# A change to a kernel

A Trainium2 kernel in raw Bass. Each change is traced through the code before it is run; then its result is given, and at the end why.

## The inputs

From the reference program:

~~~python
D_MODEL = 1024
BATCH = 1
SEQ = 256
DEPTH = 2
CTX_LEN = 256
GRID_W = 64
MIX_WIDTH = D_MODEL
A_WIDTH = MIX_WIDTH // 2
A_GROUPS = 4
A_GROUP_CH = A_WIDTH // A_GROUPS
A_CHUNK = 128
NA_HEADS = 8
NA_HEAD_DIM = (MIX_WIDTH - A_WIDTH) // NA_HEADS
NA_WIDTH = NA_HEADS * NA_HEAD_DIM
NA_WIN_ROWS = 8
NA_WIN_COLS = 16
O_NA_Q = 2 * A_WIDTH
O_NA_K = O_NA_Q + NA_WIDTH
O_NA_V = O_NA_K + NA_WIDTH
AB_IN_WIDTH = O_NA_V + NA_WIDTH
FN_WIDTH = MIX_WIDTH // 2
FN_GROUPS = 4
FN_GROUP_CH = FN_WIDTH // FN_GROUPS
GLA_HEADS = 4
GLA_VAL_WIDTH = MIX_WIDTH - FN_WIDTH
GLA_KEY_WIDTH = GLA_VAL_WIDTH // 2
GLA_DK = GLA_KEY_WIDTH // GLA_HEADS
GLA_DV = GLA_VAL_WIDTH // GLA_HEADS
GLA_LOW_RANK = 16
GLA_GATE_TEMP = 16.0
GLA_CHUNK = 64
O_Q = FN_WIDTH
O_K = O_Q + GLA_KEY_WIDTH
O_V = O_K + GLA_KEY_WIDTH
O_G = O_V + GLA_VAL_WIDTH
O_A = O_G + GLA_VAL_WIDTH
CD_IN_WIDTH = O_A + 2 * GLA_LOW_RANK
FFN_HIDDEN = -(-8 * D_MODEL // (3 * 256)) * 256
ROPE_BASE = 10000.0
RMS_EPS = 1e-6
def setup_inputs(seed=0):
    out = dict(first_inputs(seed))
    for name, value in second_inputs(seed + 1).items():
        if name != "x":
            out[name + "_2"] = value
    return out
def setup_inputs(seed=0):
    import zlib
    import numpy as np
    out = dict(_drawn_inputs(seed))
    spreads = {}
    factors = {'ab_sgu_norm_w': 4.17,
     'ab_sgu_b': 4.471,
     'ab_rel_bias': 4.228,
     'cd_decay_b_fwd': 5.575,
     'cd_decay_b_bwd': 6.329,
     'cd_head_norm_w': 4.107,
     'ev_ckv_gain_2': 6.802,
     'ev_sinks_2': 52.553,
     'od_pe_k_2': 37.632,
     'od_pe_v_2': 4.453}
    for name, (base, spread) in spreads.items():
        noise = np.random.default_rng([zlib.crc32(name.encode()), seed]).standard_normal(out[name].shape)
        drawn = base * np.exp(spread * noise) if base else spread * noise
        out[name] = jnp.asarray(drawn.astype(out[name].dtype))
    for name, factor in factors.items():
        out[name] = (out[name] * factor).astype(out[name].dtype)
    return out
~~~

## The kernel

This version passes the check below. Parts that the changes do not touch are left out, as marked.

~~~python
from contextlib import ExitStack
import math
import numpy as np
import concourse.bass as bass
from concourse import mybir
F32 = mybir.dt.float32
U32 = mybir.dt.uint32
F32R = mybir.dt.float32r
ALU = mybir.AluOpType
ACT = mybir.ActivationFunctionType
AX_X = mybir.AxisListType.X
P = 128
D = 1024
DC = D // P
SEQ = 256
CTX = 256
TT = SEQ + CTX
# ... lines 18 to 21 left out
NEG = -1e30
# ... lines 23 to 25 left out
TILES = 16
SLOT = TILES * P
RING = 6
# ... lines 29 to 44 left out
N_SMALL = _at
N_EARLY = COL["final_norm_w"][0]
ARENA = 25440
PASSES = 2
# ... lines 49 to 60 stand in the diff
FFN_AT = [SLOTS_ADA + 10 + 4]
FFN_AT.append(FFN_AT[0] + SLOTS_FFN + 8 + 4 + 4)
FFN_AT.append(FFN_AT[1] + SLOTS_FFN + 8 + 4 + 4 + 4)
HIGH_AHEAD, LOW_AHEAD = 3, 2
N_SLOTS = SLOTS_ADA + 10 + 4 + SLOTS_FFN + 8 + 4 + SLOTS_FFN + 8 + 4 + 8 + SLOTS_FFN + 7 + 4 + 4 + 8 + SLOTS_MOE
class Tally:
    def __init__(self):
        self.count, self.per, self.i = {}, {}, None
    def up(self, name, n=1):
        self.count[name] = self.count.get(name, 0) + n
        v = self.count[name]
        return v + self.i * self.per[name] if self.i is not None and name in self.per else v
    def enter(self, i, per):
        self.i, self.per, self.before = i, per, dict(self.count)
# ... lines 75 to 80 left out
def build(nc, stream, ada_stream, c_rows, small, x_t, ctx_t, mem_t, ab_bias, sgu, t5_bias, band_bias, cmp_bias, out):
    with ExitStack() as ctx:
        def sb(name, cols, dt=F32):
            return ctx.enter_context(nc.sbuf_tensor(name, [P, cols], dt))
        sems = {}
        def sem(name):
            if name not in sems:
                sems[name] = ctx.enter_context(nc.semaphore(name))
            return sems[name]
        with ExitStack() as plain:
            ring, hs, arena = (plain.enter_context(nc.sbuf_tensor(name, [P, cols], F32)) for name, cols in (
# ... lines 92 to 94 left out
        ring_part, hs_part = sb("ring_part", RING * SLOT, F32R), sb("h_part", DC * TT, F32R)
        arena_part = sb("arena_part", ARENA, F32R)
        xs = sb("x_stream", DC * TT)
        consts = sb("consts", N_SMALL)
        mod = sb("mod", 2 * 48 * 2)
        mod_scale = sb("mod_scale", 2 * 2 * DC * 2)
        silu_c = sb("silu_c", 2 * DC)
        rstd = sb("rstd", TT)
# ... lines 103 to 105 left out
        PS = [ctx.enter_context(nc.psum_tensor(f"bank{i}", [P, 512], F32)) for i in range(BANKS)]
        xv = xs[:, :].rearrange("p (c t) -> p c t", c=DC)
        hv = hs[:, :].rearrange("p (c t) -> p c t", c=DC)
        h_part = hs_part[:, :].rearrange("p (c t) -> p c t", c=DC)
        modv = mod[:, :].rearrange("p (l n s) -> p l n s", l=2, n=48)
# ... lines 111 to 116 left out
        def area(at, cols, pattern=None, **dims):
            assert at + cols <= ARENA, (at, cols)
            v = arena[:, at:at + cols]
            return v.rearrange(pattern, **dims) if pattern else v
        def part_area(at, cols, pattern=None, **dims):
            v = arena_part[:, at:at + cols]
            return v.rearrange(pattern, **dims) if pattern else v
        def shift(l, m, c, s):
            return modv[:, l, 24 * m + c, s:s + 1]
        def gain(l, m, c, s):
            return modv[:, l, 24 * m + 16 + c, s:s + 1]
        T5, BAND, CMPB = ARENA - 6656, ARENA - 2560, ARENA - 512
# ... lines 129 to 132 left out
        AT = T5 - 3 * STEP - 2048 - 1024 - 144
        pt_buf = [area(AT + 3 * STEP + 512 * i, 512) for i in range(4)]
        pt_cmp = [[area(AT + 3 * STEP + 2048 + 512 * t + 256 * u, 256) for u in range(2)] for t in range(2)]
        att_stats = area(AT + 3 * STEP + 3072, 144, "p (i k n) -> p i k n", i=3, k=3)
# ... lines 137 to 145 stand in the diff
        qT = area(4096, 2048, "p (c t) -> p c t", c=4)
# ... lines 147 to 156 stand in the diff
        act_high = part_area(6144, 2048, "p (f t) -> p f t", f=FB)
        down_acc = area(8192, 4096, "p (c t) -> p c t", c=DC)
        silu_buf = [area(12288 + 512 * i, 512) for i in range(2)]
        slot_high = [part_area(13312 + SLOT * i, SLOT) for i in range(2)]
        GA = 0
        def ga(cols, pattern=None, **dims):
# ... lines 163 to 252 left out
        def full(b):
            return sem(f"bank_full{b}")
        def free(b):
            return sem(f"bank_free{b}")
# ... lines 257 to 270 left out
            def next_bank(self):
                b = self.round % BANKS
                self.round += 1
                return self.fill(b)
# ... lines 275 to 291 left out
            def emptied(self):
                return self._nth(self.turn - 1)
            def filled(self):
                return self._nth(self.turn - 1) + 1
            def freed(self, turn):
                return free(self._turn(turn)[0]), self._nth(turn) + 1
# ... lines 298 to 347 left out
        def products(book, w, n_out, rhs, cols, kc=DC, ready=None):
# ... lines 349 to 361 left out
                            m.then_inc(sem("slots_used"), 1)
# ... lines 363 to 371 left out
                        m.then_inc(sem("slots_used"), 1)
                m.then_inc(full(b), 1)
        def token_products(book, w, lhs, tiles, n=2, cols=512):
            parts = w.slots(n)
            per = SLOT // cols
            for t in range(tiles):
                b = book.next_bank()
                book.eng.wait_ge(free(b), book.emptied())
                for k in range(DC):
                    s, j = k // per, k % per
                    m = nc.tensor.matmul(PS[b][:, 0:cols], lhs(k, t), parts[s][:, j * cols:(j + 1) * cols],
                                         start=k == 0, stop=k == DC - 1)
                    if j == 0 and ((s == 0 and t == 0) or (s > 0 and t == tiles - 1)):
                        m.then_inc(sem("slots_used"), 1)
                m.then_inc(full(b), 1)
        def sum_pe(book, name, at, cols, chunks=DC):
            b = book.next_bank()
            book.eng.wait_ge(free(b), book.emptied())
            for c in range(chunks):
                if name:
                    book.eng.wait_ge(sem(name), book.up(name))
                m = nc.tensor.matmul(PS[b][:, 0:cols], ones, at(c), start=c == 0, stop=c == chunks - 1)
            m.then_inc(full(b), 1)
        def root_act(book, cols, eps_at, n=D, to=None):
# ... lines 396 to 398 left out
            nc.scalar.activation(to, PS[b][:, 0:cols], ACT.Sqrt, bias=small_at("eps")[:, eps_at:eps_at + 1],
                                 scale=1.0 / n).then_inc(free(b), 1)
        def root_dve(book, cols, to=None):
            to = rstd[:, 0:cols] if to is None else to
            book.turn += 1
# ... lines 404 to 413 stand in the diff
            for c in range(DC):
                for s in range(sides):
                    t = slice(SEQ * s, SEQ * (s + 1))
                    book.eng.wait_ge(sem("scaled"), book.up("scaled"))
                    nc.scalar.activation(hv[:, c, t], hv[:, c, t], ACT.Identity, bias=shift(l, m, c, s))\
                        .then_inc(sem("h_ready"), 1)
        def rms_dve(book, l, m, sides, rooted=False):
            if not rooted:
                root_dve(book, SEQ * sides)
            for c in range(DC):
                for s in range(sides):
                    t = slice(SEQ * s, SEQ * (s + 1))
                    nc.vector.scalar_tensor_tensor(hv[:, c, t], xv[:, c, t], scalev[:, l, m, c, s:s + 1],
                                                   rstd[:, t], ALU.mult, ALU.mult).then_inc(sem("scaled"), 1)
        def residual_dve(book, l, m, sides, between=None):
            for c in range(DC):
                b = book.next_bank()
                book.eng.wait_ge(full(b), book.filled())
                for s in range(sides):
                    t = slice(SEQ * s, SEQ * (s + 1))
                    last = nc.vector.scalar_tensor_tensor(xv[:, c, t], PS[b][:, t], gain(l, m, c, s), xv[:, c, t],
                                                          ALU.mult, ALU.add)
                last.then_inc(free(b), 1)
                if between:
                    between(c)
# ... lines 439 to 447 left out
        def ln_act(book, n):
# ... lines 449 to 453 left out
                nc.scalar.activation(sqv[:, c, X2], xv[:, c, X2], ACT.Square).then_inc(sem("squared"), 1)
            root_act(book, SEQ, 1)
            for c in range(DC):
                book.eng.wait_ge(sem("scaled"), book.up("scaled"))
                nc.scalar.activation(xv[:, c, X2], xv[:, c, X2], ACT.Identity,
                                     bias=small_at("ln_b")[:, n * DC + c:n * DC + c + 1]).then_inc(sem("ln_ready"), 1)
        def ln_residual_dve(book, between=None):
# ... lines 461 to 467 left out
        def round_dve(book, high, value):
            nc.vector.tensor_copy(high, value).then_inc(sem("rounded"), 1)
            book.eng.wait_ge(sem("rounded"), book.up("rounded"))
        def low_dve(low, value, high):
            return nc.vector.tensor_tensor(low, value, high.bitcast(F32), ALU.subtract)
        def split_slot(book, n, i, used=None, per=RING):
            if used is not None:
                book.eng.wait_ge(sem("slots_used"), used if i is None else used + i * per)
            landed = 16 * (n // RING + 1)
            book.eng.wait_ge(sem(f"slot_landed{n % RING}"), landed if i is None else landed + i * (16 * per // RING))
# ... lines 478 to 494 stand in the diff
                    if c < DC:
                        nc.vector.scalar_tensor_tensor(hv[:, c, t], xv[:, c, t], scalev[:, l, m, c, s:s + 1],
                                                       rstd[:, t], ALU.mult, ALU.mult).then_inc(sem("scaled"), 1)
                for s in range(sides):
                    t = slice(SEQ * s, SEQ * (s + 1))
                    if c:
# ... lines 501 to 507 stand in the diff
            b = book.next_bank()
            book.eng.wait_ge(full(b), book.filled())
            nc.scalar.activation(mean[:, :], PS[b][:, X2], ACT.Identity, scale=1.0 / D).then_inc(free(b), 1)
            for c in range(DC):
                book.eng.wait_ge(sem("centred"), book.up("centred"))
                nc.scalar.activation(sqv[:, c, X2], xv[:, c, X2], ACT.Square).then_inc(sem("squared"), 1)
            root_act(book, SEQ, 1)
            biases = [small_at("ln_b")[:, n * DC + c:n * DC + c + 1] for c in range(DC)]
            for c in range(DC):
                book.eng.wait_ge(sem("scaled"), book.up("scaled"))
                nc.scalar.activation(in_high[:, c, X2], xv[:, c, X2], ACT.Identity, bias=biases[c])                    .then_inc(sem("in_high"), 1)
            for c in range(DC):
                book.eng.wait_ge(sem("in_split"), book.up("in_split"))
                nc.scalar.activation(xv[:, c, X2], xv[:, c, X2], ACT.Identity, bias=biases[c])                    .then_inc(sem("ln_ready"), 1)
        def ln_dve(book, n, split=False):
            book.turn += 1
            book.eng.wait_ge(*book.freed(book.turn - 1))
            for c in range(DC):
                nc.vector.tensor_tensor(xv[:, c, X2], xv[:, c, X2], mean[:, :], ALU.subtract)                    .then_inc(sem("centred"), 1)
            book.up("centred", DC)
            root_dve(book, SEQ)
            for c in range(DC + split):
                if c < DC:
                    nc.vector.scalar_tensor_tensor(xv[:, c, X2], xv[:, c, X2],
                                                   small_at("ln_g")[:, n * DC + c:n * DC + c + 1], rstd[:, X2],
                                                   ALU.mult, ALU.mult).then_inc(sem("scaled"), 1)
                if c and split:
                    book.eng.wait_ge(sem("in_high"), book.up("in_high"))
# ... lines 536 to 554 stand in the diff
                for _ in range(2):
                    pair.append(book.next_bank())
                    book.eng.wait_ge(free(pair[-1]), book.emptied())
                for k in range(DC):
                    book.eng.wait_ge(sem("in_split"), book.up("in_split"))
# ... lines 560 to 590 left out
        def ffn_block_dve(book, cols, nf, n, i, ahead, between=None):
# ... lines 592 to 619 left out
        def ffn_pe(book, w, low, cols):
# ... lines 621 to 628 left out
            ffn_block_pe(book, w, low, cols, FFN_REST)
        def ffn_act(book, cols):
            with nc.scalar.Fori(0, FFN_LOOPS) as i:
                book.enter(i, 16, {})
# ... lines 633 to 639 stand in the diff
                if c == 1:
# ... lines 641 to 647 stand in the diff
            with nc.vector.Fori(0, FFN_LOOPS) as i:
                book.enter(i, 16, {"rounded": FB + SLOTS_BLOCK})
                ffn_block_dve(book, cols, FB, FFN_AT[j], i, SLOTS_BLOCK + 2, in_loop)
# ... lines 651 to 668 left out
        def score_at(n, cols, skip=0):
# ... lines 670 to 678 left out
        def attention_pe(book, steps):
            turned, outs = {}, []
# ... lines 681 to 836 left out
        def step(a, units, n, seg, scale, outs, extra=0, gate=None, mask=None, sink=None, joint=False, keep=None,
                 halves=True, copy_dve=False):
# ... lines 839 to 992 left out
        def _(pe):
# ... lines 994 to 998 left out
            def h_ready(sides):
                def ready(k):
                    pe.wait_ge(sem("h_ready"), bk.up("h_ready", sides))
                return ready
# ... lines 1003 to 1005 left out
            def out_products(mixed, sides, outs, kc=DC):
                for taken in outs:
                    pe.wait_ge(*bk.freed(taken))
                products(bk, w, DC, lambda k: mixed(k), SEQ * sides, kc)
# ... lines 1010 to 1018 left out
                        m.then_inc(sem("slots_used"), 1)
# ... lines 1020 to 1023 left out
            for c in range(DC):
                pe.wait_ge(sem("squared"), bk.up("squared"))
# ... lines 1026 to 1032 left out
            for n in range(TILES):
                columns, rows = PS[b][:, 2 * n:2 * n + 2], ada_row[0:2, n * P:(n + 1) * P]
                if n == 0:
                    nc.tensor.matmul(columns, rows, ident[0:2, 0:2], start=True, stop=True)
# ... lines 1037 to 1046 stand in the diff
                b = bk.next_bank()
                pe.wait_ge(free(b), bk.emptied())
                for t in range(4):
                    m = nc.tensor.matmul(PS[b][:, t * P:(t + 1) * P], v_tok[:, t, g * P:(g + 1) * P], sgu_w[:, g, :],
                                         start=True, stop=True)
# ... lines 1052 to 1061 stand in the diff
            marks["cd_normed"] = bk.count["h_ready"]
            products(bk, w, 2, h_x, SEQ)
            products(bk, w, 2, h_all, TT)
            products(bk, w, 4, h_x, SEQ)
# ... lines 1066 to 1068 left out
            low = small_at("w_lowrank", "p (c n) -> p c n", c=DC)
# ... lines 1070 to 1266 left out
                        m.then_inc(sem("slots_used"), 1)
# ... lines 1268 to 1357 left out
                            m.then_inc(sem("slots_used"), 1)
# ... lines 1359 to 1388 left out
                                m.then_inc(sem("slots_used"), 1)
# ... lines 1390 to 1423 left out
        def _(act):
            bk = Book(act)
            def to(dst, func=ACT.Copy, rows=slice(0, P), cols=TT, scale=1.0):
                b = bk.next_bank()
                act.wait_ge(full(b), bk.filled())
                nc.scalar.activation(dst, PS[b][rows, 0:cols], func, scale=scale).then_inc(free(b), 1)
            act.wait_ge(sem("small_landed"), 16)
            nc.scalar.activation(silu_c[:, :], small_at("c2"), ACT.Silu).then_inc(sem("silu_c_ready"), 1)
            act.wait_ge(sem("x_landed"), 32)
            squares_act(bk, TT, lambda c: None)
            root_act(bk, TT, 0)
            b = bk.next_bank()
            act.wait_ge(full(b), bk.filled())
            for j in range(4):
# ... lines 1438 to 1461 stand in the diff
                act.wait_ge(sem("act_step"), bk.up("act_step"))
            nc.scalar.activation(stats[:, 20:24], stats[:, 16:20], ACT.Sqrt, bias=small_at("eps")[:, 0:1],
# ... lines 1464 to 1478 stand in the diff
            for g in range(4):
# ... lines 1480 to 1565 left out
            def cross(n):
# ... lines 1567 to 1569 left out
                bk.turn += DC
                if n == 1:
                    ln_act_split(bk, n)
                else:
                    ln_act(bk, n)
            bk.up("in_split", 2 * DC)
            cross(1)
            ffn_act(bk, SEQ)
            ln_act(bk, 2)
            for c in range(8):
# ... lines 1580 to 1598 left out
            def split_high(n, i=None):
# ... lines 1600 to 1602 left out
                where, high = moe_slot(n)
# ... lines 1604 to 1660 left out
        def _(dve):
            bk = Book(dve)
            def to(dst, rows=slice(0, P), cols=TT):
                b = bk.next_bank()
                dve.wait_ge(full(b), bk.filled())
                nc.vector.tensor_copy(dst, PS[b][rows, 0:cols]).then_inc(free(b), 1)
# ... lines 1667 to 1672 left out
                                               nw[:, l, :, 0:sides], ALU.add, ALU.mult).then_inc(sem("mod_ready"), 1)
                dve.wait_ge(sem("mod_ready"), 2 * l + m + 1)
            def with_bias(values, biases):
                nc.vector.tensor_tensor(values, values, biases, ALU.add).then_inc(sem("dve_step"), 1)
                dve.wait_ge(sem("dve_step"), bk.up("dve_step"))
            ada_bv = ada_b.rearrange("p (l n s) -> p l n s", l=2, n=48)
            def ada_chunk(chunk, rows, junk, l, n, sides):
                if sides == 2:
                    if bk.count.get("junk_written"):
                        dve.wait_ge(sem("junk_written"), bk.count["junk_written"])
                    bk.up("junk_written")
                    nc.vector.scalar_tensor_tensor(junk, chunk, 1.0, rows[:, 1, :], ALU.mult, ALU.mult,
                                                   accum_out=modv[:, l, n, 1:2]).then_inc(sem("junk_written"), 1)
                nc.vector.scalar_tensor_tensor(chunk, chunk, 1.0, rows[:, 0, :], ALU.mult, ALU.mult,
                                               accum_out=modv[:, l, n, 0:1]).then_inc(sem("chunk_used"), 1)
            def first_chunks(begin, end):
                for k in range(begin, end):
                    l, n = ADA_FIRST[k]
                    dve.wait_ge(sem(f"chunk_landed{k % FIRST_RING}"), 16 * (k // FIRST_RING + 1))
                    ada_chunk(chunks_first[k % FIRST_RING], rows_first, junk_first, l, n, 2)
            def late_chunk(k):
                l, n = (ADA_OUT + ADA_LOOP + ADA_REST)[k]
                dve.wait_ge(sem(f"late_landed{k % LATE_RING}"), 16 * (k // LATE_RING + 1))
                ada_chunk(chunks_late[k % LATE_RING], rows_late, junk_late, l, n, 2 if n < 16 else 1)
# ... lines 1697 to 1699 left out
            dve.wait_ge(full(b), bk.filled())
            nc.vector.tensor_tensor(mod[:, 0:32], PS[b][:, 0:32], ada_b[:, 0:32], ALU.add).then_inc(free(b), 1)
# ... lines 1702 to 1724 stand in the diff
            for g in range(4):
                b = bk.next_bank()
                dve.wait_ge(full(b), bk.filled())
                in4 = PS[b][:, :].rearrange("p (t q) -> p t q", t=4)
                nc.vector.scalar_tensor_tensor(
                    gate_tmp.rearrange("p (t q) -> p t q", t=4), in4, small_at("sgu_norm_w")[:, g:g + 1],
                    sgu_b[:, g:g + 1, :].broadcast_to([P, 4, P]), ALU.mult, ALU.add).then_inc(free(b), 1)
# ... lines 1732 to 1746 stand in the diff
                    for s in range(sides):
                        t = slice(SEQ * s, SEQ * (s + 1))
                        ins = nc.vector.scalar_tensor_tensor(xv[:, c, t], down_acc[:, c, t], gain(l, 1, c, s),
# ... lines 1750 to 1771 stand in the diff
            bk.turn += 4 + 2 + 2 + 4
            for t in range(4):
                to(v_gla[:, t, :])
            to(lowT[0:32, :], rows=slice(0, 32))
# ... lines 1776 to 2109 left out
            acc_residual(moe_acc)
            ln_dve(bk, 5)
# ... lines 2112 to 2138 stand in the diff
                    .then_inc(sem(f"late_landed{k % LATE_RING}"), 16)
            pool.wait_ge(sem("h_ready"), marks["cd_normed"])
            pool.dma_start(xv[:, :, SEQ:TT], mem_t.rearrange("p (c t) -> p c t", c=DC)).then_inc(sem("mem_landed"), 16)
            for taken in marks["cd_done"]:
                pool.wait_ge(*taken)
            pool.dma_start(area(T5, 4096), t5_bias).then_inc(sem("bias_landed"), 16)
# ... lines 2145 to 2152 left out
        def _(sp):
            def load(n, i=None, per=0, at=None):
                v = n - RING + 2
                if i is not None:
                    v = v + i * per
                if n >= RING:
                    sp.wait_ge(sem("slots_used"), v)
# ... lines 2160 to 2165 stand in the diff
            groups = before // RING
            with nc.sync.Fori(0, groups - 1) as i:
                for n in range(RING, 2 * RING):
                    load(n, i, RING, at=n + i * RING)
# ... lines 2170 to 2174 left out
            sp.wait_ge(sem("passes_known"), 1)
# ... lines 2176 to 2193 left out
        f, before = slice(512 * b, 512 * b + 512), slice(512 * b - 512, 512 * b)
# ... lines 2195 to 2280 left out
    for name, (at, w) in COL.items():
# ... lines 2282 to 2285 left out
    c_rows = np.broadcast_to(np.concatenate([i["c"][0], i["c_ctx"]])[None, :], (P, 2 * D))
# ... lines 2287 to 2289 left out
    tiles = [_by_row(i["ada_w"][0][:, 0:2048]), _by_column(w[:, 0:512]), _by_row(w[:, 512:1024]),
             _by_column(w[:, 1024:2048]), _by_row(w[:, 2048:2560])]
# ... lines 2292 to 2322 left out
    flat, at = stream.transpose(0, 2, 1, 3), 0
# ... lines 2324 to 2333 left out
    ab_bias = np.where(ok, rb, np.float32(NEG)).reshape(8, 2, P, SEQ).transpose(2, 0, 1, 3).reshape(P, -1)
    sgu = np.concatenate([i["ab_sgu_w"][0].transpose(2, 0, 1).reshape(P, -1),
                          np.broadcast_to(i["ab_sgu_b"][0].reshape(1, -1), (P, 512))], 1)
# ... lines 2337 to 2348 left out
def kernel(**inputs):
# ... lines 2350 to 2354 left out
    for name, a in zip(_NAMES, arrays):
        given[f"in_{name}"] = a
        args.append(nc.dram_tensor(f"in_{name}", a.shape, F32, kind="ExternalInput").ap())
# ... lines 2358 to 2361 left out
~~~

## The check

Each version is built for the chip and then run in the instruction-level simulator with its race detector on. The run must end, and the outputs must be finite and agree with the reference within bounds. A version can fail by a data race, a semaphore race, a deadlock, NaN or inf, wrong values, a read of memory that it has not written, or a refusal by the build. The simulator fills memory that was never written with NaN and refuses most reads of bytes that still belong to an earlier tile.

## Change 1, to the kernel above

~~~diff
--- before.py
+++ after.py
@@ -49,12 +49,15 @@
 MB = FE // P // FB
 LN_EVENTS = 6 * DC
 SLOTS_ADA = 16 * DC // TILES
-ADA_FIRST = [(0, n) for n in range(16, 48)]
-ADA_OUT = [(1, n) for n in range(12)]
-ADA_LOOP = [(1, n) for n in range(16, 46)]
-ADA_REST = [(1, n) for n in (12, 13, 14, 15, 46, 47)]
+ADA_FIRST = [(0, n) for n in range(16, 40)]
+ADA_OUT = [(1, n) for n in range(7, 15)]
+LOOP_TWO, LOOP_ONE = 3, 6
+ADA_LOOP = [divmod(40 + LOOP_TWO * i + j, 48) if j < LOOP_TWO else (1, 16 + LOOP_ONE * i + j - LOOP_TWO)
+            for i in range(5) for j in range(LOOP_TWO + LOOP_ONE)]
+ADA_REST = [(1, n) for n in (15, 46, 47)]
 ADA_CHUNKS = ADA_FIRST + ADA_OUT + ADA_LOOP + ADA_REST
-FIRST_RING, LATE_RING = 4, 3
+FIRST_RING, LATE_RING = 3, 3
+AB_AT = SLOTS_ADA
 SLOTS_FFN = FC * 3 * DC // TILES
 SLOTS_MOE = EXPERTS * (FE // P) * 3 * DC // TILES
 SLOTS_EXPERT = SLOTS_MOE // EXPERTS
@@ -137,9 +140,9 @@
         sqv = area(0, DC * TT, "p (c t) -> p c t", c=DC)
         ada_row = area(4096, 2048)
         CHUNK = 1024
-        rows_first, rows_late = (area(at, 2048, "p (s k) -> p s k", s=2) for at in (11264, 17920))
-        junk_first, junk_late = area(13312, CHUNK), area(19968, CHUNK)
-        chunks_first = [area(14336 + CHUNK * i, CHUNK) for i in range(FIRST_RING)]
+        rows_first, rows_late = (area(at, 2048, "p (s k) -> p s k", s=2) for at in (20320, 17920))
+        junk_first, junk_late = area(10240, CHUNK), area(19968, CHUNK)
+        chunks_first = [area(22368 + CHUNK * i, CHUNK) for i in range(FIRST_RING)]
         chunks_late = [area(20992 + CHUNK * i, CHUNK) for i in range(LATE_RING)]
         uT = area(0, 2048, "p (g t) -> p g t", g=4)
         v_tok = area(2048, 2048, "p (t c) -> p t c", t=4)
@@ -147,10 +150,16 @@
         kT = area(6144, 2048, "p (c t) -> p c t", c=4)
         v_att = area(8192, 2048, "p (t c) -> p t c", t=4)
         gate_tmp = area(10240, 512)
-        v_junk = area(10752, 512)
-        ab_biasv = area(T5, 4096, "p (h q k) -> p h q k", h=8, q=2)
-        sgu_w = area(T5 + 4096, 512, "p (g q) -> p g q", g=4)
-        sgu_b = area(T5 + 4608, 512, "p (g q) -> p g q", g=4)
+        v_junk = rstd[:, :]
+        AB_BIAS = ARENA - 5120
+        ab_biasv = area(AB_BIAS, 4096, "p (h q k) -> p h q k", h=8, q=2)
+        sgu_w = area(AB_BIAS + 4096, 512, "p (g q) -> p g q", g=4)
+        sgu_b = area(AB_BIAS + 4608, 512, "p (g q) -> p g q", g=4)
+        ab_high = part_area(11264, 4096, "p (c t) -> p c t", c=DC)
+        mixed_high = part_area(4096, 4096, "p (c t) -> p c t", c=DC)
+        ab_slot_high = [part_area(15360 + SLOT * i, SLOT) for i in range(2)]
+        out_slot_high = [part_area(SLOT * i, SLOT) for i in range(2)]
+        sq_out = area(8192, DC * TT, "p (c t) -> p c t", c=DC)
         in_high = part_area(0, 4096, "p (c t) -> p c t", c=DC)
         act_buf = area(17408, 512)
         act_low = part_area(4096, 2048, "p (f t) -> p f t", f=FB)
@@ -404,10 +413,11 @@
             book.eng.wait_ge(*book.freed(book.turn - 1))
             nc.vector.reciprocal(to, to).then_inc(sem("dve_step"), 1)
             book.eng.wait_ge(sem("dve_step"), book.up("dve_step"))
-        def squares_act(book, cols, ready):
+        def squares_act(book, cols, ready, sq=None):
+            sq = sqv if sq is None else sq
             for c in range(DC):
                 ready(c)
-                nc.scalar.activation(sqv[:, c, 0:cols], xv[:, c, 0:cols], ACT.Square).then_inc(sem("squared"), 1)
+                nc.scalar.activation(sq[:, c, 0:cols], xv[:, c, 0:cols], ACT.Square).then_inc(sem("squared"), 1)
         def rms_act(book, l, m, sides, ready):
             squares_act(book, SEQ * sides, ready)
             root_act(book, SEQ * sides, 0)
@@ -478,17 +488,31 @@
             at, high = slice(n % RING * SLOT, (n % RING + 1) * SLOT), slot_high[n % 2]
             round_dve(book, high, ring[:, at])
             low_dve(ring_part[:, at], ring[:, at], high).then_inc(sem("slot_split"), 1)
-        def rms_split_act(book, l, m, sides, ready):
-            squares_act(book, SEQ * sides, ready)
+        def slot_high_act(book, n, highs, fresh=False):
+            if not fresh:
+                book.eng.wait_ge(sem("slots_used"), n)
+            book.eng.wait_ge(sem(f"slot_landed{n % RING}"), 16 * (n // RING + 1))
+            nc.scalar.activation(highs[n % 2], ring[:, n % RING * SLOT:(n % RING + 1) * SLOT], ACT.Copy)\
+                .then_inc(sem("slot_rounded"), 1)
+        def slot_low_dve(book, n, highs):
+            at = slice(n % RING * SLOT, (n % RING + 1) * SLOT)
+            book.eng.wait_ge(sem("slot_rounded"), book.up("slot_rounded"))
+            low_dve(ring_part[:, at], ring[:, at], highs[n % 2]).then_inc(sem("slot_split"), 1)
+        def rms_split_act(book, l, m, sides, ready, sq=None):
+            squares_act(book, SEQ * sides, ready, sq)
             root_act(book, SEQ * sides, 0)
+            shift_high_act(book, l, m, sides, in_high)
+        def shift_high_act(book, l, m, sides, high):
             for c in range(DC):
                 for s in range(sides):
                     t = slice(SEQ * s, SEQ * (s + 1))
                     book.eng.wait_ge(sem("scaled"), book.up("scaled"))
-                    nc.scalar.activation(in_high[:, c, t], hv[:, c, t], ACT.Identity, bias=shift(l, m, c, s))\
+                    nc.scalar.activation(high[:, c, t], hv[:, c, t], ACT.Identity, bias=shift(l, m, c, s))\
                         .then_inc(sem("in_high"), 1)
-        def rms_split_dve(book, l, m, sides):
-            root_dve(book, SEQ * sides)
+        def rms_split_dve(book, l, m, sides, high=None, rooted=False):
+            high = in_high if high is None else high
+            if not rooted:
+                root_dve(book, SEQ * sides)
             for c in range(DC + 1):
                 for s in range(sides):
                     t = slice(SEQ * s, SEQ * (s + 1))
@@ -501,7 +525,7 @@
                         book.eng.wait_ge(sem("in_high"), book.up("in_high"))
                         ins = nc.vector.scalar_tensor_tensor(h_part[:, c - 1, t], hv[:, c - 1, t],
                                                              shift(l, m, c - 1, s),
-                                                             in_high[:, c - 1, t].bitcast(F32), ALU.add, ALU.subtract)
+                                                             high[:, c - 1, t].bitcast(F32), ALU.add, ALU.subtract)
                 if c:
                     ins.then_inc(sem("in_split"), 1)
         def ln_act_split(book, n):
@@ -536,19 +560,64 @@
                     nc.vector.scalar_tensor_tensor(h_part[:, c - 1, X2], xv[:, c - 1, X2],
                                                    small_at("ln_b")[:, n * DC + c - 1:n * DC + c],
                                                    in_high[:, c - 1, X2].bitcast(F32), ALU.add, ALU.subtract)                        .then_inc(sem("in_split"), 1)
-        def split_product(book, w, out_ap, high, low, start, stop, tile=None):
+        def split_product(book, w, out_ap, high, low, start, stop, tile=None, highs=None):
             first = w.t % TILES == 0 if tile is None else tile == 0
             if first:
                 book.eng.wait_ge(sem("slot_split"), book.up("slot_split"))
             n, at = w.t // TILES, (w.t % TILES if tile is None else tile) * P
             w.t += tile is None
-            w_high = slot_high[n % 2][:, at:at + P]
+            w_high = (highs or slot_high)[n % 2][:, at:at + P]
             w_low = ring_part[:, n % RING * SLOT + at:n % RING * SLOT + at + P]
             m = nc.tensor.matmul(out_ap, w_high, high, start=start, stop=False)
             if first:
                 m.then_inc(sem("slots_used"), 1)
             nc.tensor.matmul(out_ap, w_high, low, start=False, stop=False)
             return nc.tensor.matmul(out_ap, w_low, high, start=False, stop=stop)
+        def split_products(book, w, n_out, high, low, cols, highs, ready="in_split"):
+            pair = []
+            for n in range(2):
+                pair.append(book.next_bank())
+                book.eng.wait_ge(free(pair[-1]), book.emptied())
+            for k in range(DC):
+                book.eng.wait_ge(sem(ready), book.up(ready))
+                for n, b in enumerate(pair):
+                    m = split_product(book, w, PS[b][:, 0:cols], high[:, k, 0:cols], low[:, k, 0:cols],
+                                      k == 0, k == DC - 1, tile=n * DC + k, highs=highs)
+                    if k == DC - 1:
+                        m.then_inc(full(b), 1)
+            w.t += TILES
+            more_split_products(book, w, n_out - 2, high, low, cols, highs)
+        def more_split_products(book, w, n_out, high, low, cols, highs):
+            for n in range(n_out):
+                b = book.next_bank()
+                book.eng.wait_ge(free(b), book.emptied())
+                for k in range(DC):
+                    m = split_product(book, w, PS[b][:, 0:cols], high[:, k, 0:cols], low[:, k, 0:cols],
+                                      k == 0, k == DC - 1, highs=highs)
+                m.then_inc(full(b), 1)
+        def split_token_products(book, w, high, low, tiles, highs, n=2):
+            banks = []
+            for t in range(tiles):
+                banks.append(book.next_bank())
+                book.eng.wait_ge(free(banks[-1]), book.emptied())
+            per = DC // n
+            for k in range(DC):
+                r, j = w.t // TILES, k % per
+                if j == 0:
+                    book.eng.wait_ge(sem("slot_split"), book.up("slot_split"))
+                w_high = highs[r % 2][:, j * 512:(j + 1) * 512]
+                w_low = ring_part[:, r % RING * SLOT + j * 512:r % RING * SLOT + (j + 1) * 512]
+                for t, b in enumerate(banks):
+                    x_high, x_low = (x[:, k, t * P:(t + 1) * P] for x in (high, low))
+                    m = nc.tensor.matmul(PS[b][:, :], x_high, w_high, start=k == 0, stop=False)
+                    if j == 0 and t == 0:
+                        m.then_inc(sem("slots_used"), 1)
+                    nc.tensor.matmul(PS[b][:, :], x_high, w_low, start=False, stop=False)
+                    m = nc.tensor.matmul(PS[b][:, :], x_low, w_high, start=False, stop=k == DC - 1)
+                    if k == DC - 1:
+                        m.then_inc(full(b), 1)
+                if j == per - 1:
+                    w.t += TILES
         def ffn_block_pe(book, w, low, cols, nf, first_use=False):
             pair = []
             if first_use:
@@ -633,7 +702,7 @@
                 ffn_block_act(book, cols, FB)
                 book.leave(FFN_LOOPS)
             ffn_block_act(book, cols, FFN_REST)
-        def ffn_begin_dve(book, j, cols, more=None):
+        def ffn_begin_dve(book, j, cols, more=None, clear=True):
             def between(c):
                 if more:
                     more(c)
@@ -641,7 +710,7 @@
                     split_slot(book, FFN_AT[j], None)
                 elif c == 4:
                     split_slot(book, FFN_AT[j] + 1, None)
-                elif c == 2:
+                elif c == 2 and clear:
                     nc.vector.memset(down_acc[:, :, 0:cols], 0.0)
             return between
         def ffn_dve(book, j, cols, in_loop=None, in_rest=None):
@@ -1037,10 +1106,10 @@
                 else:
                     m = nc.tensor.transpose(columns, rows, ident[0:2, 0:2])
             m.then_inc(full(b), 1)
-            products(bk, w, 4, h_all, TT, ready=h_ready(2))
-            token_products(bk, w, lambda k, t: hv[:, k, t * P:(t + 1) * P], 4)
-            products(bk, w, 8, h_all, TT)
-            token_products(bk, w, lambda k, t: hv[:, k, t * P:(t + 1) * P], 4)
+            split_products(bk, w, 4, ab_high, h_part, TT, ab_slot_high)
+            split_token_products(bk, w, ab_high, h_part, 4, ab_slot_high)
+            more_split_products(bk, w, 8, ab_high, h_part, TT, ab_slot_high)
+            split_token_products(bk, w, ab_high, h_part, 4, ab_slot_high)
             pe.wait_ge(sem("ab_landed"), 48)
             pe.wait_ge(sem("v_normed"), bk.up("v_normed", 4))
             for g in range(4):
@@ -1052,10 +1121,9 @@
                 m.then_inc(full(b), 1)
             for taken in bk.all_freed(bk.turn - 16, 12):
                 pe.wait_ge(*taken)
-            outs = attention_pe(bk, ab_steps())
-            pe.wait_ge(sem("sgu_ready"), bk.up("sgu_ready", 4))
-            out_products(h_all, 2, outs)
-            sum_pe(bk, "squared", lambda c: sqv[:, c, :], TT)
+            attention_pe(bk, ab_steps())
+            split_products(bk, w, DC, mixed_high, h_part, TT, out_slot_high, ready="mixed_split")
+            sum_pe(bk, "squared", lambda c: sq_out[:, c, :], TT)
             ffn_pe(bk, w, h_part, TT)
             sum_pe(bk, "squared", lambda c: sqv[:, c, :], TT)
             products(bk, w, 4, h_x, SEQ, ready=h_ready(2))
@@ -1438,24 +1506,24 @@
                 m = nc.scalar.activation(ada_row[0:2, j * 512:(j + 1) * 512], PS[b][32 * j:32 * j + 2, :], ACT.Copy)
             m.then_inc(free(b), 1)
             bk.turn += 1
-            act.wait_ge(sem("mod_ready"), 1)
             def silu_rows(rows, times):
                 act.wait_ge(sem("c_rows_landed"), 16 * times)
                 nc.scalar.activation(rows, rows, ACT.Silu).then_inc(sem("c_rows_ready"), 1)
-            def rms_shift(l, m, sides):
-                for c in range(DC):
-                    for s in range(sides):
-                        t = slice(SEQ * s, SEQ * (s + 1))
-                        act.wait_ge(sem("scaled"), bk.up("scaled"))
-                        nc.scalar.activation(hv[:, c, t], hv[:, c, t], ACT.Identity, bias=shift(l, m, c, s))\
-                            .then_inc(sem("h_ready"), 1)
-            rms_shift(0, 0, 2)
+            slot_high_act(bk, AB_AT, ab_slot_high, fresh=True)
+            act.wait_ge(sem("mod_ready"), 1)
+            shift_high_act(bk, 0, 0, 2, ab_high)
+            slot_high_act(bk, AB_AT + 1, ab_slot_high, fresh=True)
             silu_rows(rows_first, 1)
             for g in range(4):
                 to(uT[:, g, :], ACT.Gelu_apprx_tanh)
+                if g == 1:
+                    slot_high_act(bk, AB_AT + 2, ab_slot_high)
+            slot_high_act(bk, AB_AT + 3, ab_slot_high)
+            slot_high_act(bk, AB_AT + 4, ab_slot_high)
             for t in range(4):
                 to(v_tok[:, t, :], ACT.Gelu_apprx_tanh)
             act.wait_ge(*bk.freed(bk.turn - 1))
+            slot_high_act(bk, AB_AT + 5, ab_slot_high)
             for t in range(4):
                 nc.scalar.activation(v_junk, v_tok[:, t, :], ACT.Square, accum_out=stats[:, 16 + t:17 + t])\
                     .then_inc(sem("act_step"), 1)
@@ -1464,15 +1532,27 @@
                                  scale=1.0 / 512).then_inc(sem("v_root"), 1)
             for c in range(4):
                 to(qT[:, c, :])
+                if c == 1:
+                    slot_high_act(bk, AB_AT + 6, ab_slot_high)
+            for n in range(7, 10):
+                slot_high_act(bk, AB_AT + n, ab_slot_high)
             bk.turn += 4 + 4 + 4
             act.wait_ge(sem("ab_landed"), 48)
+            act.wait_ge(sem("sgu_ready"), 4)
+            slot_high_act(bk, AB_AT + 10, out_slot_high, fresh=True)
+            slot_high_act(bk, AB_AT + 11, out_slot_high, fresh=True)
             attention_act(bk, ab_steps())
+            act.wait_ge(*bk.freed(bk.turn - 1))
+            for c in range(DC):
+                nc.scalar.activation(mixed_high[:, c, :], hv[:, c, :], ACT.Copy).then_inc(sem("mixed_high"), 1)
+            slot_high_act(bk, AB_AT + 12, out_slot_high)
+            slot_high_act(bk, AB_AT + 13, out_slot_high)
             silu_rows(rows_late, 2)
             bk.turn += DC
             last = lambda c: act.wait_ge(*bk.freed(bk.turn - DC + c))
             added = lambda c: act.wait_ge(sem("ffn_added"), bk.up("ffn_added"))
             act.wait_ge(sem("mod_ready"), 2)
-            rms_split_act(bk, 0, 1, 2, last)
+            rms_split_act(bk, 0, 1, 2, last, sq_out)
             ffn_act(bk, TT)
             act.wait_ge(sem("mod_ready"), 4)
             rms_act(bk, 1, 0, 2, added)
@@ -1702,23 +1782,34 @@
             dve.wait_ge(*bk.freed(bk.turn - 1))
             mod_scaled(0, 0)
             dve.wait_ge(sem("x_landed"), 32)
-            rms_dve(bk, 0, 0, 2, rooted=True)
+            slot_low_dve(bk, AB_AT, ab_slot_high)
+            rms_split_dve(bk, 0, 0, 2, ab_high, rooted=True)
+            slot_low_dve(bk, AB_AT + 1, ab_slot_high)
             bk.turn += 4 + 4
             dve.wait_ge(sem("c_rows_ready"), 1)
-            first_chunks(0, 20)
+            for n in range(2, 7):
+                first_chunks(3 * n - 6, 3 * n - 3)
+                slot_low_dve(bk, AB_AT + n, ab_slot_high)
             dve.wait_ge(sem("v_root"), bk.up("v_root"))
             nc.vector.reciprocal(stats[:, 20:24], stats[:, 20:24]).then_inc(sem("dve_step"), 1)
             dve.wait_ge(sem("dve_step"), bk.up("dve_step"))
             for t in range(4):
                 nc.vector.tensor_scalar(v_tok[:, t, :], v_tok[:, t, :], stats[:, 20 + t:21 + t], None, ALU.mult)\
                     .then_inc(sem("v_normed"), 1)
-            first_chunks(20, 32)
+            first_chunks(15, 18)
+            slot_low_dve(bk, AB_AT + 7, ab_slot_high)
+            first_chunks(18, 21)
+            bk.turn += 4
+            for c in range(2):
+                to(kT[:, c, :])
+            slot_low_dve(bk, AB_AT + 8, ab_slot_high)
+            first_chunks(21, 24)
             dve.wait_ge(sem("chunk_used"), len(ADA_FIRST))
-            with_bias(modv[:, 0, 16:48, :], ada_bv[:, 0, 16:48, :])
+            with_bias(modv[:, 0, 16:40, :], ada_bv[:, 0, 16:40, :])
             mod_scaled(0, 1)
-            bk.turn += 4
-            for c in range(4):
+            for c in range(2, 4):
                 to(kT[:, c, :])
+            slot_low_dve(bk, AB_AT + 9, ab_slot_high)
             for t in range(4):
                 to(v_att[:, t, :])
             dve.wait_ge(sem("ab_landed"), 48)
@@ -1732,15 +1823,22 @@
                 dve.wait_ge(*bk.freed(bk.turn - 1))
                 nc.vector.tensor_tensor(hv[:, g, :], gate_tmp, uT[:, g, :], ALU.mult).then_inc(sem("sgu_ready"), 1)
                 dve.wait_ge(sem("sgu_ready"), bk.up("sgu_ready"))
+            slot_low_dve(bk, AB_AT + 10, out_slot_high)
+            slot_low_dve(bk, AB_AT + 11, out_slot_high)
             attention_dve(bk, ab_steps())
+            for c in range(DC):
+                dve.wait_ge(sem("mixed_high"), bk.up("mixed_high"))
+                low_dve(h_part[:, c, :], hv[:, c, :], mixed_high[:, c, :]).then_inc(sem("mixed_split"), 1)
             nc.vector.memset(junk_late[:, 0:1], 0.0).then_inc(sem("late_room"), 1)
             def out_chunks(c):
                 if c == 0:
+                    slot_low_dve(bk, AB_AT + 12, out_slot_high)
                     dve.wait_ge(sem("c_rows_ready"), 2)
-                if c < 6:
-                    late_chunk(2 * c)
-                    late_chunk(2 * c + 1)
-            residual_dve(bk, 0, 0, 2, between=ffn_begin_dve(bk, 0, TT, out_chunks))
+                elif c == 2:
+                    slot_low_dve(bk, AB_AT + 13, out_slot_high)
+                for k in ((), (0,), (1,), (2, 3), (4,), (5,), (6, 7), ())[c]:
+                    late_chunk(k)
+            residual_dve(bk, 0, 0, 2, between=ffn_begin_dve(bk, 0, TT, out_chunks, clear=False))
             rms_split_dve(bk, 0, 1, 2)
             def ffn_residual(l, sides):
                 for c in range(DC):
@@ -1750,22 +1848,35 @@
                                                              xv[:, c, t], ALU.mult, ALU.add)
                     ins.then_inc(sem("ffn_added"), 1)
                 dve.wait_ge(sem("ffn_added"), bk.up("ffn_added", DC))
+            mod_flat = mod[:, :].rearrange("p (n s) -> p n s", s=2)
             def loop_chunks(f, i):
-                for j in ((0, 1), (2,), (3, 4), (5,))[f]:
+                for j in ((0, 1), (2, 3, 4), (5, 6), (7, 8))[f]:
                     k = len(ADA_OUT) + j
-                    dve.wait_ge(sem(f"late_landed{k % LATE_RING}"), i * 32 + 16 * (k // LATE_RING + 1))
-                    nc.vector.scalar_tensor_tensor(
-                        chunks_late[k % LATE_RING], chunks_late[k % LATE_RING], 1.0, rows_late[:, 0, :], ALU.mult, ALU.mult,
-                        accum_out=modv[:, 1, bass.ds(i * 6 + ADA_LOOP[j][1], 1), 0]).then_inc(sem("chunk_used"), 1)
+                    chunk = chunks_late[k % LATE_RING]
+                    dve.wait_ge(sem(f"late_landed{k % LATE_RING}"), i * 48 + 16 * (k // LATE_RING + 1))
+                    if j < LOOP_TWO:
+                        at = bass.ds(i * LOOP_TWO + 40 + j, 1)
+                        dve.wait_ge(sem("junk_written"), i * LOOP_TWO + bk.count["junk_written"] + j)
+                        nc.vector.scalar_tensor_tensor(junk_late, chunk, 1.0, rows_late[:, 1, :], ALU.mult, ALU.mult,
+                                                       accum_out=mod_flat[:, at, 1]).then_inc(sem("junk_written"), 1)
+                    else:
+                        at = bass.ds(i * LOOP_ONE + 48 + 16 + j - LOOP_TWO, 1)
+                    nc.vector.scalar_tensor_tensor(chunk, chunk, 1.0, rows_late[:, 0, :], ALU.mult, ALU.mult,
+                                                   accum_out=mod_flat[:, at, 0]).then_inc(sem("chunk_used"), 1)
             def rest_chunks(f, i):
-                for k in ((42, 43, 44), (45, 46, 47))[f]:
-                    late_chunk(k)
-                if f == 1:
+                if f == 0:
+                    bk.up("junk_written", 5 * LOOP_TWO)
+                    late_chunk(len(ADA_OUT + ADA_LOOP))
+                else:
+                    late_chunk(len(ADA_OUT + ADA_LOOP) + 1)
+                    late_chunk(len(ADA_OUT + ADA_LOOP) + 2)
                     dve.wait_ge(sem("chunk_used"), len(ADA_CHUNKS))
+                    with_bias(modv[:, 0, 40:48, :], ada_bv[:, 0, 40:48, :])
                     with_bias(modv[:, 1, 0:16, :], ada_bv[:, 1, 0:16, :])
                     with_bias(modv[:, 1, 16:48, 0], ada_bv[:, 1, 16:48, 0])
                     mod_scaled(1, 0)
                     mod_scaled(1, 1, 1)
+            dve.wait_ge(sem("cleared"), 1)
             ffn_dve(bk, 0, TT, loop_chunks, rest_chunks)
             ffn_residual(0, 2)
             rms_dve(bk, 1, 0, 2)
@@ -2112,27 +2223,24 @@
         @block.gpsimd
         def _(pool):
             pool.dma_start(consts[:, 0:N_EARLY], small[:, 0:N_EARLY]).then_inc(sem("small_landed"), 16)
-            pool.dma_start(xv[:, :, 0:SEQ], x_t.rearrange("p (c t) -> p c t", c=DC)).then_inc(sem("x_landed"), 16)
-            pool.dma_start(xv[:, :, SEQ:TT], ctx_t.rearrange("p (c t) -> p c t", c=DC)).then_inc(sem("x_landed"), 16)
             pool.wait_ge(sem("slots_used"), 6)
-            pool.dma_start(area(11264, 2048), c_rows).then_inc(sem("c_rows_landed"), 16)
-            def first_chunk(k):
+            pool.dma_start(area(20320, 2048), c_rows).then_inc(sem("c_rows_landed"), 16)
+            for k in range(len(ADA_FIRST)):
                 if k >= FIRST_RING:
                     pool.wait_ge(sem("chunk_used"), k - FIRST_RING + 1)
                 pool.dma_start(chunks_first[k % FIRST_RING], ada_stream[k, :, :])\
                     .then_inc(sem(f"chunk_landed{k % FIRST_RING}"), 16)
-            for k in range(16):
-                first_chunk(k)
-            pool.dma_start(area(T5 + 4096, 1024), sgu).then_inc(sem("ab_landed"), 16)
-            pool.dma_start(area(T5, 4096), ab_bias).then_inc(sem("ab_landed"), 16)
-            for k in range(16, 24):
-                first_chunk(k)
-            pool.dma_start(consts[:, N_EARLY:], small[:, N_EARLY:]).then_inc(sem("ab_landed"), 16)
-            for k in range(24, len(ADA_FIRST)):
-                first_chunk(k)
+                if k == 12:
+                    pool.dma_start(consts[:, N_EARLY:], small[:, N_EARLY:]).then_inc(sem("ab_landed"), 16)
+            pool.wait_ge(sem("chunk_used"), len(ADA_FIRST))
+            pool.dma_start(area(AB_BIAS + 4096, 1024), sgu).then_inc(sem("ab_landed"), 16)
+            pool.dma_start(area(AB_BIAS, 4096), ab_bias).then_inc(sem("ab_landed"), 16)
             pool.wait_ge(sem("late_room"), 1)
             pool.dma_start(area(17920, 2048), c_rows).then_inc(sem("c_rows_landed"), 16)
             for k in range(len(ADA_CHUNKS) - len(ADA_FIRST)):
+                if k == len(ADA_OUT):
+                    pool.wait_ge(sem("in_split"), 2 * DC)
+                    nc.gpsimd.memset(down_acc[:, :, :], 0.0).then_inc(sem("cleared"), 1)
                 if k >= LATE_RING:
                     pool.wait_ge(sem("chunk_used"), len(ADA_FIRST) + k - LATE_RING + 1)
                 pool.dma_start(chunks_late[k % LATE_RING], ada_stream[len(ADA_FIRST) + k, :, :])\
@@ -2160,6 +2268,8 @@
                 at = n if at is None else at
                 sp.dma_start(ring[:, n % RING * SLOT:(n % RING + 1) * SLOT], stream[at, :, :])\
                     .then_inc(sem(f"slot_landed{n % RING}"), 16)
+            sp.dma_start(xv[:, :, 0:SEQ], x_t.rearrange("p (c t) -> p c t", c=DC)).then_inc(sem("x_landed"), 16)
+            sp.dma_start(xv[:, :, SEQ:TT], ctx_t.rearrange("p (c t) -> p c t", c=DC)).then_inc(sem("x_landed"), 16)
             for n in range(RING):
                 load(n)
             before = N_SLOTS - SLOTS_MOE
~~~

### Trace

1. Inventory of the diff.
- Constants: `ADA_FIRST` 24 chunks, `ADA_OUT` 8, `ADA_LOOP` 45, `ADA_REST` 3; `FIRST_RING` 3; `AB_AT` = 8.
- Arena: rows_first 20320, junk_first 10240, chunks_first 22368; `v_junk` becomes `rstd`; AB_BIAS = 20320; new ab_high 11264, mixed_high 4096, ab_slot_high 15360, out_slot_high 0, sq_out 8192.
- `squares_act` gains `sq`. New `slot_high_act`, `slot_low_dve`, `shift_high_act`; `rms_split_dve` gains `high` and `rooted`.
- New split product helpers. `ffn_begin_dve` can skip its memset.
- PE: AB input and output products become split products.
- ACT and DVE: slot rounding interleaved, semaphores slot_rounded, slot_split, in_high, in_split, mixed_high, mixed_split; loop chunks nine per trip.
- Pool and SP: x loads move to SP, sgu and bias loads wait for `chunk_used` 24, Pool clears `down_acc` and raises `cleared`.

2. Chunks. 24+8+45+3 = 80, as 32+12+30+6. Loop flat indices are 40+3i+j: 40..42 on trip 0, 46..48 on trip 2, 52..54 on trip 4, so layer 0's 40..47 and layer 1's 0..6. With 7..14 and 15 the first sixteen columns of layer 1 are covered; 16..45 come from six per trip, then 46 and 47. `mod_flat` has 96 columns, so 48+16+6i+j-3 reaches 93. Gain (0,1) at 40..47 gets its bias in `rest_chunks`, before `ffn_residual`.

3. Do the ring waits fit? k = 8+j; nine chunks are three per ring slot, hence `i * 48`. For j=0, k=8: ring 2, 16*3 = 48, its third landing. `junk_written` stands at 24+8 = 32 before the loop; trip i waits 32+3i+j, and 47 follows with `bk.up("junk_written", 5 * LOOP_TWO)`. Closed.

4. Arena overlaps. rows_first ends at 22368 and three chunks end at 25440 = ARENA. The sgu and bias DMAs cover 20320..25440 after `pool.wait_ge(sem("chunk_used"), len(ADA_FIRST))`. gate_tmp overlaps junk_first, and DVE itself has waited for `chunk_used` 24. v_junk on rstd: ACT has taken all 16 `scaled` events, so DVE's reads of rstd are over. out_slot_high covers uT and v_tok; `act.wait_ge(sem("sgu_ready"), 4)` follows DVE's read of uT and the PE products that read v_tok. Closed.

5. Can rounding deadlock? Slots 8 and 9 are fresh. High 10 needs `slots_used` 10, that is slot 9 started, whose low part follows the input split. High 14 comes after qT 0 and 1 (slot 12) and needs slot 13 started; DVE supplies low 13 before it waits for high 14. High 16 needs slot 15, whose low is issued after `v_normed`; `v_root` was raised before qT. High 17 needs slot 16, whose low follows kT 0 and 1 from slot 14. Slot 17's low follows kT 2 and 3 from slot 15. At the output, high 21 needs slot 20 started; DVE issues low 20 before waiting for `c_rows_ready` 2. No cycle is seen, with eight banks taken from PSUM's size.

6. Is a high buffer overwritten too soon? `slot_high_act` waits `slots_used` >= n; the n-th increment is slot n-1's first matmul, so n-2 is finished, since the Trainium skill's TensorE page says matmuls complete in program order. Token slots increment at j == 0, t == 0, likewise. Weight offsets j*512, four per 2048-column slot, fit.

7. Mixed split. ACT waits for the last freed attention turn, then copies hv; DVE waits `mixed_high` per c and subtracts in place; PE waits `mixed_split` 1..8. Which engine empties each attention output is in left-out lines, so nothing is concluded there.

8. Pool's clear. `pool.wait_ge(sem("in_split"), 2 * DC)` is 16: 8 from the AB split plus 8 from `rms_split_dve(bk, 0, 1, 2)`. sq_out shares `down_acc`'s bytes, and its PE reads precede the root and thus those events. DVE then waits `cleared`. Closed. The clear's 16 shows that `in_split` now carries eight events more than before.

9. Who else counts `in_split`? Each engine's Book counts only its own `up` calls. PE's `split_products` calls `up` eight times for the AB part, so PE stays in step. ACT never calls it there: `shift_high_act` takes only `scaled`. ACT's account is the unchanged line `bk.up("in_split", 2 * DC)` ahead of `cross(1)`, which runs `ln_act_split`.

10. What should that account be? In the passing version ACT then waits for 17..24. These must be reachable by the eight increments of `cross(1)`, so at least 16 came before; more than 16 would already have left the guard stale. So it was 16. The AB call `rms_split_dve(bk, 0, 0, 2, ab_high, rooted=True)` reaches `ins.then_inc(sem("in_split"), 1)` for c = 1..8, so the true value before `cross(1)` is 24, while ACT's book still holds 16. The new waits are again 17..24, all met by old increments.

11. Does another chain order the accesses? Guarded on ACT: `nc.scalar.activation(xv[:, c, X2], xv[:, c, X2], ...)`, an in-place write. The other side is DVE's `scalar_tensor_tensor(h_part[:, c - 1, X2], xv[:, c - 1, X2], ...)`. DVE's order is s0, s1, h0, s2, h1, ..., s7, h6, h7. ACT's last in_high copy needs `scaled` from s7. DVE is a strict FIFO, so h0..h5 lie before s7 and are covered. h6 and h7 lie after it: h6 waits the seventh in_high, h7 the eighth. After its eighth copy ACT proceeds to writes of xv 0..7 with stale waits.

12. For c = 6 and c = 7, then, DVE reads xv while ACT may write it, with no event from h6 or h7 to ACT. Is it perhaps ordered by in_high? That orders ACT's earlier copy before DVE's read, not DVE's read before ACT's later write. ACT's six preceding writes only give time. If ACT won, the bias would enter h_part twice; the race exists even if values survive.

13. Is it a semaphore race instead? All `in_split` increments are DVE's, in one order; the threshold is merely eight too low. The conflict is on SBUF bytes of xv.

14. Weighing. The chunk rings, slot rounding and arena reuse close; the attention emptying order is unseen. The certain fault is ACT's in_split account, 16 against a true 24, leaving xv chunks 6 and 7 unordered in `cross(1)`. It needs no rare schedule for a race detector to see it. The forecast is a data race.

Verdict before the run: it fails with a data race (chance of passing: 6 in 100).

### Result

The version read memory that it had not written, or went out of bounds.

~~~text
RuntimeError: Attempt to read data for sbuf tensor ring_part (id: 9) accessed memory that's potentially conflicting with
  - ring (line 94, 
~~~

## Trying a fix

The message, cut after "line 94", names a read through `ring_part` (id 9) of bytes still belonging to `ring`. At c = 0 `out_chunks` issues low 20, the 13th `slot_split` of slots 8..20. At c = 1 `between` runs `split_slot(book, FFN_AT[j], None)`: slot 22 raises the 14th. Low 21 comes only at c = 2, by the change's `elif c == 2:`. PE's 14th wait belongs to slot 21, so it can read ring place 3 unsplit. Low 21 must precede slot 22's; `more(c)` runs first in `between`, so c = 1 suffices and slot 22 keeps its place. The other printed slot lows are in order. Separately, the count that steps 9 to 12 found stale, ACT's `in_split` 16 against 24, is mended too.

~~~diff
--- before.py
+++ after.py
@@ -1653,5 +1653,5 @@
                 else:
                     ln_act(bk, n)
-            bk.up("in_split", 2 * DC)
+            bk.up("in_split", 3 * DC)
             cross(1)
             ffn_act(bk, SEQ)
@@ -1835,5 +1835,5 @@
                     slot_low_dve(bk, AB_AT + 12, out_slot_high)
                     dve.wait_ge(sem("c_rows_ready"), 2)
-                elif c == 2:
+                elif c == 1:
                     slot_low_dve(bk, AB_AT + 13, out_slot_high)
                 for k in ((), (0,), (1,), (2, 3), (4,), (5,), (6, 7), ())[c]:
~~~

The `slot_split` events now follow slots 20, 21, 22, 23, as PE consumes them. No new wait cycle arises: ACT issues high 21 before the `silu_rows(rows_late, 2)` that DVE already awaits at c = 0, and high 21 needs only slot 20 started. With the account at 24, ACT waits for 25..32, which `cross(1)` itself raises if, as is likely, 16 was exact before. The remaining risk is a hidden fault in attention emptying or arena reuse, whose lines are partly left out. Chance of passing: 70 in 100.

The patched version passed the check.

The pass bears out the slot order: with low 21 at c = 1, the 14th `slot_split` belongs to slot 21. This cures the fault and gives up no part of the change. DVE already waits at c = 0 for `c_rows_ready` 2, which ACT raises after high 21. High 21 waits also for its slot to land, which the try left out; that load needs only `slots_used` 17, so there is still no cycle. The `in_split` hunk changes only waits of ACT that guard `xv`, so it cannot have removed the message about `ring_part`. It was not tested alone, so no run proves its need, and the patched version was not run on a chip.

## Why change 1 failed

`slot_split` carries no slot number: a wait for a count is met by whichever split raised it. The rule comes from the code, where DVE must raise the counter in the order in which PE uses the slots.

Before the change, the output products had no split slots and did not wait for `slot_split`. Slot 22 was then the first to raise it, so its place in the callback could displace no other slot. The change put the fourteen earlier slots, 8 to 21, on the same counter: 20 and 21 are split in the callback, and 21 came behind that place.

A chip could be harmed too: by the code, whenever PE gets there before low 21, the full weight enters where the small remainder belongs.

The trace in hindsight. Step 5 stopped short. It asked only whether rounding could deadlock. It noted that "DVE issues low 20 before waiting for `c_rows_ready` 2" and never placed low 21 against the FFN splits. It did not ask whether each `slot_split` increment met the wait meant for it. Step 14 then said that slot rounding closes, which is false.

Step 10's stale account follows from the printed code and the passing start: ACT held 16 where 24 increments had come. The patched version has `bk.up("in_split", 3 * DC)`. No run showed that race by itself, because it lies in `cross(1)`, after the output projection. Step 14 called it the certain fault and forecast a data race from it. Failure was rightly forecast, but of another kind, because the fault in slot order comes earlier and stopped the run.

To carry over. When several places in the code raise one counting semaphore, write the slot number beside every increment in the order in which they come, and check that the count of each wait includes the increment of its own slot; equal totals and the absence of a cycle do not show that a wait is met by its own slot.
